# A change to a kernel

A Trainium2 kernel in raw Bass. Each change is traced through the code before it is run; then its result is given, and at the end why.

## The inputs

From the reference program:

~~~python
D_MODEL = 2048
BATCH = 1
SEQ = 256
DEPTH = 1
D_MIX = D_MODEL
DA_WIDTH = D_MIX // 2
DA_HEADS = 8
DA_V_DIM = DA_WIDTH // DA_HEADS
DA_HEAD_DIM = DA_V_DIM // 2
HG_WIDTH = D_MIX - DA_WIDTH
HG_HEADS = 8
HG_V_DIM = HG_WIDTH // HG_HEADS
HG_K_DIM = 128
HG_KEY_WIDTH = HG_HEADS * HG_K_DIM
HG_CHUNK = 64
SPLIT_SIZES = (DA_WIDTH, DA_WIDTH, DA_WIDTH, HG_KEY_WIDTH, HG_KEY_WIDTH, HG_WIDTH, HG_WIDTH)
D_IN = sum(SPLIT_SIZES)
Q_BLOCK = 128
NUM_BUCKETS = 32
MAX_DISTANCE = 128
N_MEM = 256
MEM_HEADS = 4
MEM_HEAD_DIM = D_MODEL // MEM_HEADS
D_FF = 5632
CONV_WIDTH = 3
EPS = 1e-6
CHUNK = 64
HEAD_DIM = 128
D_MIX_2 = D_MODEL
W_A = 6 * HEAD_DIM
W_B = 6 * HEAD_DIM
N_POOL_GROUPS = 4
POOL_WINDOWS = (2, 4, 8, 16)
G_C = HEAD_DIM
W_C = N_POOL_GROUPS * G_C
D_IN_TOT = 3 * W_A + 2 * W_B + W_C
K_SHORT = 3
K_CONFORMER = 31
K_FFN = 3
RMS_EPS = 1e-6
LN_EPS = 1e-5
_drawn_inputs = setup_inputs
def setup_inputs(seed=0):
    out = dict(first_inputs(seed))
    for name, value in second_inputs(seed + 1).items():
        if name != "x":
            out[name + "_2"] = value
    return out
def setup_inputs(seed=0):
    import zlib
    import numpy as np
    out = dict(_drawn_inputs(seed))
    spreads = {}
    factors = {'lam_q1': 8.0,
     'norm_mem_w': 4.077,
     'mem_kv_norm_w': 2.868,
     'conv_b': 3.121,
     'conv_b_bias_2': 6.047,
     'ln_b_bias_2': 8.0,
     'conv_ffn_bias_2': 7.009}
    for name, (base, spread) in spreads.items():
        noise = np.random.default_rng([zlib.crc32(name.encode()), seed]).standard_normal(out[name].shape)
        drawn = base * np.exp(spread * noise) if base else spread * noise
        out[name] = __import__('jax').numpy.asarray(drawn.astype(out[name].dtype))
    for name, factor in factors.items():
        out[name] = (out[name] * factor).astype(out[name].dtype)
    return out
~~~

## The kernel

This version passes the check below. Parts that the changes do not touch are left out, as marked.

~~~python
import concourse.bass as bass
from concourse import mybir
from collections import namedtuple
from contextlib import ExitStack, contextmanager
F32 = mybir.dt.float32
F32R = mybir.dt.float32r
U32 = mybir.dt.uint32
ALU = mybir.AluOpType
ACT = mybir.ActivationFunctionType
AX = mybir.AxisListType.X
P = 128
TOK = 256
# ... lines 13 to 22 left out
WB = 768
SLOTS = 4
CW = 1024
BANK = 512
EPS = 1e-6
LN_EPS = 1e-5
NEG = -1e30
BIAS_SCALE = 8.0
LAM_INIT = 0.2
WINDOWS = (2, 4, 8, 16)
NREL = 384
UPAD = 2
PPAD = 16
GPAD = CONF_TAPS - 1
GEMMS = [
    ("hg_fm", 8, 2, KT, False, "dve"), ("hg_i", 8, 1, KT, True, "act"), ("da_fm", 8, 2, KT, False, "dve"),
    ("da_v", 8, 1, KT, True, "act"), ("hg_g", 8, 1, KT, False, "dve"), ("mem_k", 8, 2, KT, False, "dve"),
    ("mem_v", 8, 2, KT, True, "act"), ("out", 8, 2, KT, False, "x"), ("mem_q", 8, 2, KT, False, "dve"), ("mem_o", 8, 2, KT, False, "x"),
    ("up", 4, 22, KT, False, "dve"), ("down", 4, 4, FT, False, "x"), ("conf", 4, 3, KT, False, "dve"),
    ("pool", 4, 1, KT, False, "dve"), ("gated", 6, 3, KT, False, "dve"), ("out_2", 4, 4, KT, True, "dve"),
    ("up_2", 4, 22, KT, False, "dve"), ("down_2", 4, 4, FT, True, "dve"),
# ... lines 44 to 51 stand in the diff
def parts_of(name, b):
    parts, chunk, tile = [], 0, 0
    for n, kind in enumerate(PARTS.get((name, b), "")):
        chunks, tiles = {"Q": (4, 2), "F": (8, 4)}[kind]
        free = parts[n - 2].tile // 2 + parts[n - 2].tiles // 2 if n >= 2 else 0
        parts.append(Part(kind, chunk, chunks, tile, tiles, 2 * (n % 2), free))
        chunk, tile = chunk + chunks, tile + tiles
    return parts
def pieces_of(name, b):
    return [Piece(part.kind, part.bank + i, part.chunk + part.chunks) for part in parts_of(name, b) for i in range(part.tiles // 2)]
class Gemm:
    pass
def plan():
    found, chunk, block = {}, 0, 0
    evac = {"act": 0, "dve": 0, "x": 0}
    for name, tiles, blocks, kt, token_major, reader in GEMMS:
        g = Gemm()
        g.name, g.tiles, g.blocks, g.kt, g.token_major, g.reader = name, tiles, blocks, kt, token_major, reader
        g.chunks = kt * tiles // 8
        g.first_chunk = chunk
        g.first_block = block
        g.banks = tiles // 2
        g.first_evac = evac[reader]
        g.before = found[GEMMS[len(found) - 1][0]] if found else None
# ... lines 76 to 82 left out
STATS = [("hg_fm", 0), ("mem_k", 1), ("mem_q", 0), ("up", 1), ("conf", 0), ("up_2", 1)]
STD_END = [2, 4, 5, 6, 8, 9]
def sum_banks(gemms):
    return [3 + 4 * ((gemms[name].first_block + (n not in (3, 5))) % 2) for n, (name, _) in enumerate(STATS)]
GROUPS = [
    ("in", 8, False), ("mem", 8, False), ("mix_h", 4, True), ("mix_a", 4, True), ("mem_q", 8, False),
    ("mem_o", 8, False), ("up", 8, False), ("down", FT, True), ("in_2", 8, False),
    ("pool", 2, False), ("gated", 3, True), ("conf", 3, False), ("up_2", 8, False), ("down_2", FT, True),
# ... lines 91 to 111 left out
PCOL = {}
# ... lines 113 to 148 left out
def build(nc, A):
    GM, NCHUNK = plan()
# ... lines 151 to 153 left out
    with ctx:
# ... lines 155 to 292 left out
        mturned, mp_t_done, mpv_done = sem("mturned"), sem("mp_t_done"), sem("mpv_done")
        conv_read, silu_done = sem("conv_read"), sem("silu_done")
        first_kept, up_scaled, tap_made = sem("first_kept"), sem("up_scaled"), sem("tap_made")
        conf_used, pool_made, pool_mixed = (sem(n) for n in ("conf_used", "pool_made", "pool_mixed"))
        ln_src, ln_mean, ln_centred, ln_sq, ln_var, ln_std, ln_scaled, ln_read = (
            sem(n) for n in ("ln_src", "ln_mean", "ln_centred", "ln_sq", "ln_var", "ln_std", "ln_scaled", "ln_read"))
        stored, kk_ready, x_reloaded = sem("stored"), sem("kk_ready"), sem("x_reloaded")
        block = ctx.enter_context(nc.Block())
        LAST_STORES = (3, 0, 2), (5, 2, 2), (7, 4, 2), (8, 6, 1), (9, 7, 1)
        def end_bank(t, q):
            return y_bank(GM["down_2"], 2 * t + q // 2, q % 2)
        def attention_steps(slots):
            return {k: t for t, k in enumerate(slots)}
        HOSTS = ("mem_k", 0), ("mem_k", 1), ("mem_v", 0), ("mem_v", 1)
        HOST_PE = [4, 6, 8, 10, 12, 14, 15]
        HOST_EW = [c + 2 for c in HOST_PE]
        def results(parity, i):
            return ps[:, 4 * parity + i].rearrange("p (a t) -> p a t", a=2)
        QUARTERS = [(name, b, i) for name, tiles, blocks, kt, token_major, reader in GEMMS if reader == "dve" and tiles == 8
                    for b in range(blocks) for i, p in enumerate(pieces_of(name, b)) if p.kind == "Q"]
        def quarter(parity, piece):
# ... lines 314 to 321 stand in the diff
            return [k - SLOTS] if slots is None else slots.get(k, ())
        def run_product(eng, g, split, piece, first=None, extra=None, also=None, slots=None, loops=()):
            base = g.first_chunk // SLOTS
            per = g.chunks // SLOTS
            def one(b, parity):
                static = isinstance(b, int)
                for k in range(SLOTS, g.chunks + SLOTS):
                    if not (g.name == "down_2" and static and b == g.blocks - 1 and k >= g.chunks):
                        split(base + per * b + k // SLOTS, k % SLOTS)
                    if static and b == 0:
                        if first:
                            first(k)
                    else:
                        for i in late_pieces(g, b - 1, k, slots):
                            piece(b - 1, i, 1 - parity)
                    if static:
                        for i in own_pieces(g, b, k):
                            piece(b, i, parity)
                    if also:
                        also(b, k)
                    if extra and static and b == g.blocks - 1:
                        extra(k)
            one(0, g.first_block % 2)
            last = g.blocks - 1 if extra or also else g.blocks
            pairs = (last - 1) // 2
            if pairs < 2 or also:
                pairs = 0
            if pairs:
                par0 = (g.first_block + 1) % 2
                with eng.Fori(0, pairs) as m:
                    with ExitStack() as inner:
                        for steps, count in loops:
                            inner.enter_context(steps.loop(m, pairs, 2 * count))
                        for d in range(2):
                            one(2 * m + (1 + d), (par0 + d) % 2)
            for b in range(1 + 2 * pairs, g.blocks):
                one(b, (g.first_block + b) % 2)
        def run_halves(eng, g, split, pieces, first, extra=None, loops=()):
            def one(b, parity, before=None):
                static = isinstance(b, int)
                for k in range(SLOTS, g.chunks + SLOTS):
                    if static:
                        split(*divmod(g.first_chunk + g.chunks * b + k, SLOTS))
                    else:
                        split(g.first_chunk // SLOTS + g.chunks // SLOTS * b + k // SLOTS, k % SLOTS)
                    if static and b == 0:
                        first(k)
                    else:
                        pieces(*(divmod(b - 1, 2) if static else before), k, 1 - parity)
                    if extra and static and b == g.blocks - 1:
                        extra(k)
            pairs = (g.blocks - 2) // 2 if loops is not None else 0
            for b in range(2):
                one(b, (g.first_block + b) % 2)
            if pairs:
                with eng.Fori(0, pairs) as m:
                    with ExitStack() as inner:
                        for steps, count in loops:
                            inner.enter_context(steps.loop(m, pairs, 2 * count))
                        for d in range(2):
                            one(2 * m + (2 + d), (g.first_block + d) % 2, (m + d, 1 - d))
            for b in range(2 + 2 * pairs, g.blocks):
                one(b, (g.first_block + b) % 2)
# ... lines 385 to 391 left out
        def half_end(g, chunks):
            return [max(n for n, (of, _) in enumerate(chunks) if of == h) for h in range(4)]
# ... lines 394 to 397 left out
        def tail(g, piece, at=None):
            last, parity = g.blocks - 1, (g.first_block + g.blocks - 1) % 2
            def go(k):
                for i in late_pieces(g, last, k, at):
                    piece(last, i, parity)
            return go
        def by_slot(fn, k0, pairs):
            def go(k):
                if 0 <= k - k0 < len(pairs):
                    fn(pairs[k - k0])
            return go
        def both(*fns):
            def go(k):
                for fn in fns:
                    fn(k)
            return go
# ... lines 414 to 420 left out
        LEVEL_HOST = [("da_fm", 0)] * 3 + [("da_fm", 1)] * 3 + [("da_v", 0)]
        def level_banks(level):
            return host_banks(LEVEL_HOST[level])
        KDEC_BANKS, REC_BANKS, HG_BANKS, DA_BANKS = (host_banks(h) for h in (("da_fm", 0), ("da_v", 0), ("hg_g", 0), ("out", 0)))
        def memory_banks(turn):
            return host_banks(("mem_q", 1)) if turn == 0 else host_banks(("mem_o", 0))
# ... lines 427 to 434 left out
        def _(sp):
            first_source = 16 * SOURCES["hg_fm"]
# ... lines 437 to 492 left out
            for n, (h, rows) in enumerate(OUT_2_CHUNKS):
# ... lines 494 to 497 left out
            half_blocks(GM["up_2"])
# ... lines 499 to 505 left out
        def _(pool):
            late = slice(PCOL["conv_w"], PCOL["conv_a_w_2"])
            pool.wait_ge(x_loaded[2], 16)
            for early in (slice(PCOL["norm_mix_w"] + KT, late.start), slice(late.stop, NPAR)):
                pool.dma_start(par[:, early], A["params"][:, early]).then_inc(params_loaded, 16)
# ... lines 511 to 556 left out
            pool.dma_start(par[:, late], A["params"][:, late]).then_inc(late_params, 16)
# ... lines 558 to 584 left out
            pool.wait_ge(chunk_used, GM["up_2"].end_chunk)
            pool.dma_start(w_row[1][:, :], row_dram[2 * KT:3 * KT].rearrange("k p -> (k p)").partition_broadcast(P)).then_inc(row_loaded, 16)
        @block.scalar
        def _(act):
# ... lines 589 to 600 left out
            def keep_quarters(g, dst):
                def piece(b, i, parity):
                    if (g.name, b, i) not in QUARTERS:
                        return
                    p = pieces_of(g.name, b)[i]
                    act.wait_ge(chunk_used, g.first_chunk + g.chunks * b + p.chunks)
                    if (g.name, b) == ("da_fm", 1):
# ... lines 608 to 610 left out
            hg_keep = keep_quarters(GM["hg_fm"], lambda b, i: hg_q[:, 2 * i:2 * i + 2])
            da_keep = keep_quarters(GM["da_fm"], lambda b, i: (da_q, da_k)[b][:, 2 * i:2 * i + 2])
            gate_keep = keep_quarters(GM["hg_g"], lambda b, i: hg_gate[:, 2 * i:2 * i + 2])
            mk_keep = keep_quarters(GM["mem_k"], lambda b, i: mk[:, 8 * b + 2 * i:8 * b + 2 * i + 2])
            mq_keep = keep_quarters(GM["mem_q"], lambda b, i: mq[:, 8 * b + 2 * i:8 * b + 2 * i + 2])
# ... lines 616 to 638 left out
            mem_pair = lambda j: round_pair(j, mem_x, of_weight("mem_kv_norm_w"), lambda j: act.wait_ge(mem_loaded, 16) if j == 0 else None)
            mq_pair = lambda j: round_pair(j, x, of_weight("norm_mem_w"), of_x(0))
            up_pair = lambda j: round_pair(j, x, of_weight("norm_ffn_w"), of_x(1))
            in_2_pair = lambda j: round_pair(j, x, lambda t: w_pair[:, 1, t:t + 1], of_x(2))
            up_2_pair = lambda j: round_pair(j, x, of_weight("norm_ffn_pre_2"), of_x(4))
            def square_pairs(v, turn, slots=(8, ((0, 1), (2, 3), (4, 5), (6, 7)))):
                def go(q):
                    for j in q:
                        act.wait_ge(x_updated, 8 * v + j + 1)
                        if turn > 1:
                            act.wait_ge(sum_done, (2, 3, 5)[turn - 2] + 1)
                        nc.scalar.activation(sq_all[:, j], x[:, 2 * j:2 * j + 2], ACT.Square).then_inc(pair_squared, 1)
                return by_slot(go, *slots)
# ... lines 652 to 693 left out
            def beside_f(b, k):
                if (b, k) == (1, 17):
                    bias_out()
                if (b, k) == (1, 6):
                    act.wait_ge(dve_evac, GM["hg_fm"].first_evac + 4)
# ... lines 699 to 702 left out
            run_product(act, GM["hg_fm"], split, hg_keep, both(by_slot(in_pair_and_square, SLOTS, (2, None, 3, None, 4, None, 5, None, 6, 7)), at_slot(14, exponents),
                                                               at_slot(14, rows_out), at_slot(18, in_root)), also=beside_f)
# ... lines 705 to 719 left out
            run_product(act, GM["hg_i"], split, nothing, tail(GM["hg_fm"], hg_keep), also=beside_i)
# ... lines 721 to 732 left out
            run_product(act, GM["da_fm"], split, da_keep, tail(GM["hg_i"], v_hg_out, PAIRS_AT_ONCE), also=beside_da)
# ... lines 734 to 737 left out
                for j in range(4):
                    act.wait_ge(head_mean, 4 * n + j + 1)
                    steps.inc(nc.scalar.activation(scaled[:, 2 * j:2 * j + 2], ps[:, bank0 + j].rearrange("p (a t) -> p a t", a=2), ACT.Ln,
                                                   scale=1.0 / P, bias=cc("eps", 0, 1)))
                for j in range(4):
                    steps.wait()
                    nc.scalar.activation(scaled[:, 2 * j:2 * j + 2], scaled[:, 2 * j:2 * j + 2], ACT.Exp, scale=-0.5).then_inc(head_rstd, 1)
            def head_hi(j, out, at0, stage):
                act.wait_ge(operand_src, SRC[stage] + j + 1)
                nc.scalar.activation(op_hi[:, at0 + 2 * j:at0 + 2 * j + 2], out[:, 2 * j:2 * j + 2], ACT.Copy).then_inc(operand_hi, 1)
            def rec_out(j):
                act.wait_ge(rec_done, j + 1)
                if j == 0:
                    act.wait_ge(level_mm, 7)
                nc.scalar.activation(r_e[:, 2 * j:2 * j + 2], ps[:, REC_BANKS + j].rearrange("p (a t) -> p a t", a=2), ACT.Copy).then_inc(rec_copied, 1)
                head_square(j, r_j, r_e, (rec_copied, j + 1))
            def beside_da_v(b, k):
                if k in (17, 18):
                    rec_out(2 * k - 34)
                    rec_out(2 * k - 33)
# ... lines 758 to 764 stand in the diff
                nk = P * (qb + 1)
                for m in range(2):
                    nc.scalar.activation(logit[:, item % 2, m, 0:nk], logit[:, item % 2, m, 0:nk], ACT.Exp,
                                         scale=1.0 / BIAS_SCALE, bias=small[:, 8 + 4 * (item % 2) + m:9 + 4 * (item % 2) + m],
                                         accum_out=small[:, 16 + 4 * (item % 2) + m:17 + 4 * (item % 2) + m]).then_inc(probs_done, 1)
            def turn_out(item, bank0):
                qb = item % 2
                act.wait_ge(attn_turned, item + 1)
                if item >= 2:
                    act.wait_ge(av_done, item - 1)
                nk = P * (qb + 1)
                nc.scalar.activation(attn_t[:, item % 2, 0:nk], ps[:, bank0 + 2, 0:nk], ACT.Copy).then_inc(attn_t_done, 1)
            def head_out(h, bank0):
                act.wait_ge(av_done, 2 * h + 2)
                nc.scalar.activation(da_o[:, h], ps[:, bank0 + 3, 0:TOK], ACT.Copy).then_inc(da_copied, 1)
            def attention(host, k):
                if k not in HOST_EW:
                    return
                t, item, bank0 = HOST_EW.index(k), 4 * host, host_banks(HOSTS[host])
                if 2 <= t < 6:
                    turn_out(item + t - 2, bank0)
                if t < 4:
                    probs(item + t)
                if t in (4, 6):
                    head_out((item + t - 4) // 2, bank0)
            def beside_mem_k(b, k):
                attention(b, k)
                if (b, k) == (0, 6):
                    act.wait_ge(dve_evac, GM["hg_g"].end_evac)
# ... lines 794 to 800 stand in the diff
                    for j in range(4):
                        head_square(j, da_sq, da_o, (da_copied, 2 * j + 2))
            mv_out = take_token_major(GM["mem_v"], lambda b, i: mv[i // 2][:, CW * b + (i % 2) * BANK:CW * b + (i % 2 + 1) * BANK], 1)
            run_product(act, GM["mem_v"], split, mv_out, tail(GM["mem_k"], mk_keep), slots=PAIRS_AT_ONCE, also=beside_mem_v,
                        extra=by_slot(lambda j: head_hi(j, r_j, 0, "mix_h"), 12, range(4)))
            def mix_a_hi():
                for j in range(4):
# ... lines 808 to 814 stand in the diff
                    it = 4 * turn + t - 2
                    h, qb = divmod(it, 2)
                    act.wait_ge(mturned, it + 1)
                    if h >= 2:
                        act.wait_ge(mpv_done, 2 * (h - 1))
                    nc.scalar.activation(mp_t[:, h % 2, :, qb * P:(qb + 1) * P],
                                         ps[:, bank0 + 1, 0:TOK].rearrange("p (k t) -> p k t", k=2), ACT.Copy).then_inc(mp_t_done, 1)
                if t < 4:
                    item = 4 * turn + t
                    act.wait_ge(mneg_done, item + 1)
                    nc.scalar.activation(mp[:, item % 2], ps[:, bank0, 0:TOK], ACT.Exp, scale=M_SCALE,
                                         bias=small[:, 8 + item % 2:9 + item % 2],
                                         accum_out=small[:, 16 + item % 2:17 + item % 2]).then_inc(mprobs_done, 1)
                if t in (4, 6):
                    for j in range(2):
                        q = 2 * (2 * turn + (t - 4) // 2) + j
                        act.wait_ge(mpv_done, q + 1)
                        nc.scalar.activation(op_hi[:, 2 * q:2 * q + 2], ps[:, bank0 + 2 + j].rearrange("p (a t) -> p a t", a=2), ACT.Copy).then_inc(operand_hi, 1)
            run_product(act, GM["mem_q"], split, mq_keep,
# ... lines 834 to 840 stand in the diff
                def keep(b, kind, parity):
                    block_done(g, 2 * b + kind)
                    act.wait_ge(conv_read, read0 + 2 * b + kind)
                    first, _ = two_sums(parity, 0, 4)
                    nc.scalar.activation(up[:, :, UPAD:UPAD + TOK], first, ACT.Copy).then_inc(first_kept, 1)
                def taps(b, kind):
                    buf = (cg, cv)[kind]
                    act.wait_ge(up_scaled, turn * g.blocks + 2 * b + kind + 1)
                    if kind == 0:
                        act.wait_ge(operand_src, s0 + 4 * b)
                    else:
                        act.wait_ge(operand_ready, q0 + 4 * b)
                    for t in range(4):
                        ins = nc.scalar.activation(buf[:, t], up[:, t, UPAD:UPAD + TOK], ACT.Identity,
                                                   scale=par[:, bass.ds(PCOL[w] + 4 * FT + kind * FT + t + 4 * b, 1)],
                                                   bias=par[:, bass.ds(PCOL[bname] + kind * FT + t + 4 * b, 1)])
                    ins.then_inc(tap_made, 1)
                def gate(b):
                    act.wait_ge(conv_read, read0 + 2 * b + 1)
                    nc.scalar.activation(cg[:, :], cg[:, :], ACT.Silu).then_inc(silu_done, 1)
                def high(b):
                    act.wait_ge(operand_src, s0 + 4 * b + 4)
                    nc.scalar.activation(g_hi[:, bass.ds(4 * b, 4)], cv[:, :], ACT.Copy).then_inc(operand_hi, 4)
                def pieces(b, kind, k, parity):
# ... lines 865 to 871 left out
                    if kind == 0 and k == (11 if at_first else 10):
                        gate(b)
# ... lines 874 to 877 left out
            gate = feed_forward(GM["up"], GM["down"], 0, 3, "conv_w", "conv_b")
            run_halves(act, GM["up"], split, gate, both(by_slot(up_pair, SLOTS, range(4, 8)), square_pairs(1, 2)))
            run_halves(act, GM["down"], split, lambda b, kind, k, parity: None, last_pieces(GM["up"], gate), extra=by_slot(in_2_pair, 14, range(6)), loops=None)
# ... lines 881 to 898 left out
            run_product(act, GM["conf"], split, nothing, by_slot(in_2_pair, SLOTS + 1, range(6, 8)), also=beside_conf)
            run_product(act, GM["pool"], split, nothing, both(at_slot(SLOTS, lambda: conf_gate(2)), at_slot(SLOTS + 2, lambda: first_tap(2))))
# ... lines 901 to 918 left out
            run_product(act, GM["gated"], split, nothing, also=beside_gated)
# ... lines 920 to 976 left out
            y_root(0, 1)
            def half_pair(t):
                if t == 0:
                    act.wait_ge(half_added, 1)
                else:
                    act.wait_ge(x_updated, 8 * 4 + 1)
                ts = slice(t * P, (t + 1) * P)
                for e in range(2):
                    ins = nc.scalar.activation(op_hi[:, e, ts], x[:, e, ts], ACT.Copy, scale=pc("norm_ffn_pre_2", e))
                ins.then_inc(half_rounded if t == 0 else operand_hi, 1)
            y_scale(out_2, 0, 1, 0, 1)
            half_pair(0)
            y_scale(out_2, 0, 1, 1, 2)
            half_pair(1)
            late_split(0)
            y_scale(out_2, 0, 1, 2, 4)
            up_2_pair(1)
            y_scale(out_2, 0, 1, 4, 6)
            late_split(1)
            up_2_pair(2)
            y_scale(out_2, 0, 1, 6, 8)
# ... lines 998 to 1004 stand in the diff
            y_square(down_2, 1, 3, 0)
            y_root(1, 0)
            y_scale(down_2, 1, 0, 0, 6)
            y_scale(down_2, 1, 0, 6, 8)
            y_square(down_2, 1, 3, 1)
            y_root(1, 1)
            for pair in range(0, 8, 2):
                y_scale(down_2, 1, 1, pair, pair + 2)
        @block.vector
        def _(dve):
            steps = Steps(dve, dve_steps)
            upd = Steps(dve, x_updated)
            STT = nc.vector.scalar_tensor_tensor
            TT = nc.vector.tensor_tensor
            TS = nc.vector.tensor_scalar
            def split(u, s):
                dve.wait_ge(hi_rounded, SLOTS * u + (s + 1))
                TT(w_lo[:, s], raw[:, s], w_hi[:, s].bitcast(F32), ALU.subtract).then_inc(chunk_split, 1)
            def nothing(b, i, parity):
                pass
            def block_done(g, b):
                dve.wait_ge(chunk_used, g.first_chunk + g.chunks * b + g.chunks)
            def piece_done(g, b, i):
                dve.wait_ge(chunk_used, g.first_chunk + g.chunks * b + pieces_of(g.name, b)[i].chunks)
            def add_to_x(g):
                def piece(b, i, parity):
                    if (g.name, b) in PARTS:
                        p = pieces_of(g.name, b)[i]
                        t = x[:, 8 * b + 2 * i:8 * b + 2 * i + 2]
                        piece_done(g, b, i)
                        if p.kind == "F":
# ... lines 1036 to 1049 left out
            def take(g, dst, slot):
                def piece(b, i, parity):
                    if (g.name, b) in PARTS:
                        p, t = pieces_of(g.name, b)[i], dst(b, i)
                        piece_done(g, b, i)
                        if p.kind == "F":
# ... lines 1056 to 1086 left out
            mem_pair = low_pair("mem", mem_x, of_weight("mem_kv_norm_w"))
            mq_pair = low_pair("mem_q", x, of_weight("norm_mem_w"))
            up_pair = low_pair("up", x, of_weight("norm_ffn_w"))
            in_2_pair = low_pair("in_2", x, lambda t: w_pair[:, 1, t:t + 1])
            up_2_pair = low_pair("up_2", x, of_weight("norm_ffn_pre_2"))
# ... lines 1092 to 1141 left out
            hg_out = take(GM["hg_fm"], lambda b, i: (r_kk, hg_q)[b][:, 2 * i:2 * i + 2], 0)
# ... lines 1143 to 1162 left out
            run_product(dve, GM["hg_fm"], split, hg_out,
                        both(by_slot(lambda j: None if j is None else in_pair(j), SLOTS, (2, None, 3, None, 4, None, 5, None, 6, 7)), at_slot(13, scalars), at_slot(15, scalars_on),
                             at_slot(19, lambda: inverse_root(0, True))), slots=PAIRS_AT_ONCE, also=beside_f)
# ... lines 1166 to 1198 left out
            def beside_i(b, k):
# ... lines 1200 to 1212 left out
                if k == 14:
                    dve.wait_ge(dve_evac, GM["hg_fm"].end_evac)
# ... lines 1215 to 1217 left out
            run_product(dve, GM["hg_i"], split, nothing, tail(GM["hg_fm"], hg_out, PAIRS_AT_ONCE), also=beside_i)
# ... lines 1219 to 1227 left out
            da_out = take(GM["da_fm"], lambda b, i: (da_q, da_k)[b][:, 2 * i:2 * i + 2], 0)
            run_product(dve, GM["da_fm"], split, da_out, slots=four, also=beside_da)
# ... lines 1230 to 1239 left out
                ins.then_inc(state_made, 1)
            def beside_da_v(b, k):
                if k == 9:
                    keep(6)
                if k == 12:
                    make_state(0)
                    make_state(1)
                if k == 14:
                    make_state(2)
            run_product(dve, GM["da_v"], split, nothing, tail(GM["da_fm"], da_out, four), also=beside_da_v)
            normed = [0]
            def head_norm(src, out, weight, scaled, n):
                for j in range(4):
                    dve.wait_ge(head_rstd, 4 * n + j + 1)
                    sl = slice(2 * j, 2 * j + 2)
                    ins = STT(out[:, sl], src[:, sl], weight, scaled[:, sl], ALU.mult, ALU.mult)
                    if n:
                        ins.then_inc(operand_src, 1)
                    else:
                        normed[0] = steps.inc(ins)
            def head_low(j, out, at0, stage):
# ... lines 1261 to 1267 stand in the diff
                dve.wait_ge(logits_done, item + 1)
                if item == 0:
                    dve.wait_ge(bias_made, 4)
                if item >= 2:
                    dve.wait_ge(attn_done, item - 1)
                h = item // 2
                lg = logit[:, item % 2, :, 0:nk]
                t = steps.inc(TT(lg, ps[:, bank0:bank0 + 2, 0:nk],
                                 spread(bias[:, h, TOK - nk:TOK], 2), ALU.add))
                steps.wait(t)
                c = 8 + 4 * (item % 2)
                t = steps.inc(nc.vector.reduce_max(small[:, c + 2:c + 4], lg, AX))
                steps.wait(t)
                TS(small[:, c:c + 2], small[:, c + 2:c + 4], -1.0 / BIAS_SCALE, None, ALU.mult).then_inc(negmax_done, 1)
            def softmax_mix(item):
                qb = item % 2
                nk = P * (qb + 1)
                dve.wait_ge(probs_done, 2 * item + 2)
                c = 16 + 4 * (item % 2)
                t = steps.inc(nc.vector.reciprocal(small[:, c + 2:c + 4], small[:, c:c + 2]))
# ... lines 1288 to 1303 left out
                    softmax_mix(item + t - 1)
            GATE_AT = [(0, 15), (0, 18), (0, 19), (1, 5)]
            def beside_mem_k(b, k):
                attention(b, k)
                if (b, k) in GATE_AT:
                    dve.wait_ge(gate_act, 2)
                    j = GATE_AT.index((b, k))
                    if j == 0:
                        steps.wait(normed[0])
                    sl = slice(2 * j, 2 * j + 2)
                    TT(r_j[:, sl], r_j[:, sl], hg_gate[:, sl], ALU.mult).then_inc(operand_src, 1)
                if (b, k) == (0, 9):
                    inverse_root(1, True)
            mk_out = take(GM["mem_k"], lambda b, i: mk[:, 8 * b + 2 * i:8 * b + 2 * i + 2], 1)
            run_product(dve, GM["mem_k"], split, mk_out, slots=PAIRS_AT_ONCE, also=beside_mem_k,
                        first=both(tail(GM["hg_g"], gate_out, PAIRS_AT_ONCE), by_slot(mem_pair, SLOTS, range(4, 8))))
            run_product(dve, GM["mem_v"], split, nothing, tail(GM["mem_k"], mk_out, PAIRS_AT_ONCE), also=lambda b, k: attention(2 + b, k),
                        extra=by_slot(lambda j: head_low(j, r_j, 0, "mix_h"), 12, range(4)))
            def mix_a_low():
                for j in range(4):
                    head_low(j, da_sq, 8, "mix_a")
# ... lines 1325 to 1331 stand in the diff
                    item = 4 * turn + t
                    dve.wait_ge(mlogits_done, item + 1)
                    if item >= 2:
                        dve.wait_ge(mnormed, item - 1)
                    n = steps.inc(nc.vector.reduce_max(small[:, 12 + item % 2:13 + item % 2], ps[:, bank0, 0:TOK], AX))
                    steps.wait(n)
                    TS(small[:, 8 + item % 2:9 + item % 2], small[:, 12 + item % 2:13 + item % 2], -M_SCALE, None, ALU.mult).then_inc(mneg_done, 1)
                if 1 <= t < 5:
                    it = 4 * turn + t - 1
                    dve.wait_ge(mprobs_done, it + 1)
                    n = steps.inc(nc.vector.reciprocal(small[:, 20 + it % 2:21 + it % 2], small[:, 16 + it % 2:17 + it % 2]))
                    steps.wait(n)
                    TS(mp[:, it % 2], mp[:, it % 2], small[:, 20 + it % 2:21 + it % 2], None, ALU.mult).then_inc(mnormed, 1)
                if t in (4, 6):
                    for j in range(2):
                        q = 2 * (2 * turn + (t - 4) // 2) + j
                        rest_of(op_hi[:, 2 * q:2 * q + 2], op_lo[:, 2 * q:2 * q + 2], ps[:, bank0 + 2 + j].rearrange("p (a t) -> p a t", a=2), READY["mem_o"] + q)
            mq_out = take(GM["mem_q"], lambda b, i: mq[:, 8 * b + 2 * i:8 * b + 2 * i + 2], 0)
            run_product(dve, GM["mem_q"], split, mq_out, slots=PAIRS_AT_ONCE,
                        first=both(tail(GM["out"], add_to_x(GM["out"]), PAIRS_AT_ONCE), by_slot(mq_pair, SLOTS, range(4, 8)), at_slot(15, lambda: inverse_root(2))),
# ... lines 1352 to 1358 stand in the diff
                def col(tap, kind, t, b):
                    return par[:, bass.ds(PCOL[w] + (2 * tap + kind) * FT + t + 4 * b, 1)]
                def gather(b, kind, parity):
                    dve.wait_ge(first_kept, turn * g.blocks + 2 * b + kind + 1)
                    _, second = two_sums(parity, 0, 4)
                    TT(up[:, :, UPAD:UPAD + TOK], up[:, :, UPAD:UPAD + TOK], second, ALU.add).then_inc(dve_evac, 2)
                def scale(b, kind):
                    dve.wait_ge(dve_evac, g.first_evac + 4 * b + 2 * kind + 2)
                    TT(up[:, :, UPAD:UPAD + TOK], up[:, :, UPAD:UPAD + TOK], spread(rstd[:, 1], 4), ALU.mult).then_inc(up_scaled, 1)
                ts = {}
                def conv(b, kind, tap):
                    buf = (cg, cv)[kind]
                    if tap:
                        dve.wait_ge(tap_made, turn * g.blocks + 2 * b + kind + 1)
                    for t in range(4):
                        if tap == 0:
                            steps.wait(ts[t])
                        ins = STT(buf[:, t], up[:, t, tap:tap + TOK], col(tap, kind, t, b), buf[:, t], ALU.mult, ALU.add)
                        if tap:
                            ts[t] = steps.inc(ins)
                        elif t == 3:
# ... lines 1380 to 1410 left out
            run_halves(dve, GM["up"], split, conv, both(tail(GM["mem_o"], add_to_x(GM["mem_o"]), PAIRS_AT_ONCE), by_slot(up_pair, SLOTS + 1, range(4, 8)),
# ... lines 1412 to 1424 left out
            run_halves(dve, GM["down"], split, add_two, last_pieces(GM["up"], conv), extra=by_slot(in_2_pair, 14, range(6)), loops=None)
# ... lines 1426 to 1474 left out
            run_product(dve, GM["conf"], split, nothing, also=beside_conf,
                        first=both(last_pieces(GM["down"], add_two), by_slot(in_2_pair, SLOTS + 1, range(6, 8)),
                                   at_slot(10, margins)))
            run_product(dve, GM["pool"], split, nothing,
                        both(at_slot(SLOTS, lambda: conf_out(2)), at_slot(SLOTS + 1, lambda: conf_glu(2)),
# ... lines 1480 to 1573 left out
            run_product(dve, GM["gated"], split, nothing, also=beside_gated)
# ... lines 1575 to 1613 left out
            whole(out_2, (at_slot(SLOTS, lambda: gated_out(2)), at_slot(SLOTS + 1, lambda: gated_conv(2)), at_slot(SLOTS + 3, lambda: gated_low(2)),
                          lambda n: some_taps({4: 3, 5: 3, 9: 3, 10: 3}.get(n, 4)) if n < 11 else None, at_slot(13, ln_centre), at_slot(16, ln_scale),
                          at_slot(18, ln_low), by_slot(final_norm_pair, 19, range(8)), weighing_beside(out_2, 0, half_end(out_2, OUT_2_CHUNKS))), keep_back)
# ... lines 1617 to 1623 left out
            def half_low(t):
                dve.wait_ge(*((half_rounded, 1) if t == 0 else (operand_hi, READY["up_2"] + 1)))
# ... lines 1626 to 1640 left out
            up_2_pair(1)
            add_pair(2)
            late_split(1)
            up_2_pair(2)
            add_pair(3)
            late_split(2)
            up_2_pair(3)
            add_pair(4)
            conv, zeros = feed_forward(GM["up_2"], GM["down_2"], 1, 5, "conv_ffn_w_2", "conv_ffn_bias_2")
            run_halves(dve, GM["up_2"], split, conv, both(by_slot(up_2_pair, SLOTS, range(4, 8)), by_slot(add_pair, SLOTS, range(5, 8)),
                                                          at_slot(9, zeros)), loops=((steps, 4),))
            whole(down_2, (last_pieces(GM["up_2"], conv), weighing_beside(down_2, 1, half_end(down_2, DOWN_2_CHUNKS))), down_2.chunks * down_2.blocks)
# ... lines 1653 to 1669 left out
        def _(pe):
# ... lines 1671 to 1674 left out
            def product(g, hi, lo, ready, at=None):
                def one_part(b, parity, part):
# ... lines 1677 to 1679 left out
                    for c in range(part.chunk, part.chunk + part.chunks):
# ... lines 1681 to 1688 left out
                        if part.kind == "F":
# ... lines 1690 to 1765 left out
            def product_halves(g, both, ready, at=None, peeled=2, sequence=TWO_TILES):
                def one(b, parity):
# ... lines 1768 to 1773 left out
                    for c in range(g.chunks):
# ... lines 1775 to 1780 left out
                        for kind, row, t in sequence:
                            k = 2 * c + row
                            cs = slice((4 * row + t) * P, (4 * row + t + 1) * P)
                            if kind == HI:
                                last = mm(ps[:, 4 * parity + t], w_hi[:, s, cs], both[:, k].rearrange("p a t -> p (a t)"), k == 0, False)
                            else:
                                last = mm(ps[:, 4 * parity + t, TOK:2 * TOK], w_lo[:, s, cs], both[:, k, 0], False, k == g.kt - 1)
# ... lines 1788 to 1819 left out
            def beside_first(b, c):
                if (b, c) == (1, 7):
                    pe.wait_ge(table_loaded, 48)
                    pe.wait_ge(dve_evac, GM["hg_fm"].first_evac + 4)
# ... lines 1824 to 1848 left out
            product(GM["hg_fm"], op_hi, op_lo, halves("in"), beside_first)
# ... lines 1850 to 1898 left out
            def beside_da(b, c):
# ... lines 1900 to 1904 left out
                if (b, c) == (1, 6):
                    pe.wait_ge(dve_evac, GM["da_fm"].first_evac + 4)
                if (b, c) in LEVEL_PE:
                    level_product(LEVEL_PE[b, c])
            def beside_da_v(b, c):
                if c == 0:
                    pe.wait_ge(level_kept, 6)
                if c == 6:
                    pe.wait_ge(dve_evac, GM["da_fm"].end_evac)
# ... lines 1914 to 1928 left out
            product(GM["da_fm"], op_hi, op_lo, halves("in"), beside_da)
            product(GM["da_v"], op_hi, op_lo, halves("in"), beside_da_v)
            product(GM["hg_g"], op_hi, op_lo, halves("in"), beside_hg_g)
# ... lines 1932 to 1972 left out
            def beside_mem_k(b, c):
                if (b, c) == (0, 0):
                    pe.wait_ge(head_rstd, 4)
                if (b, c) == (0, 5):
                    pe.wait_ge(dve_evac, GM["hg_g"].end_evac)
# ... lines 1978 to 1989 left out
            product(GM["mem_k"], op_hi, op_lo, halves("mem"), beside_mem_k)
# ... lines 1991 to 2007 left out
            def mvalues(h, bank0):
                pe.wait_ge(mp_t_done, 2 * h + 2)
                for j in range(2):
                    q = 2 * h + j
                    if q >= 2:
                        pe.wait_ge(operand_ready, READY["mem_o"] + q - 1)
# ... lines 2014 to 2018 left out
            def memory_attention(turn, t):
                bank0, item = memory_banks(turn), 4 * turn
                if t == 0:
                    past, b = order[GM["mem_q"].first_block + turn]
                    pe.wait_ge(evacs[past.reader], past.first_evac + past.banks * (b + 1))
                    pe.wait_ge(dve_evac, GM["mem_k"].end_evac)
# ... lines 2025 to 2034 left out
            def beside_mem_o(b, c):
                if (b, c) == (0, 0):
                    pe.wait_ge(operand_ready, READY["mem_o"] + 4)
                if b == 0 and c in MEM_PE:
                    memory_attention(1, MEM_PE.index(c))
            product(GM["mem_q"], op_hi, op_lo, halves("mem_q"), beside(2, more=beside_mem_q))
            product(GM["mem_o"], op_hi, op_lo, halves("mem_o"), beside_mem_o)
# ... lines 2042 to 2085 left out
            def product_tokens(g, hi, lo, chunks, ready, at=None):
                ends = half_end(g, chunks)
                by_token = len(chunks) - BY_TOKEN[g.name]
                def rows(n, t):
# ... lines 2090 to 2092 left out
                    first = n == min(i for i, (of, _) in enumerate(chunks) if of == h)
# ... lines 2094 to 2100 left out
                for n, (h, pair) in enumerate(chunks):
# ... lines 2102 to 2158 left out
            def beside_up_2():
                sums_at = beside_up(GM["up_2"], 5)
                def at(b, c):
# ... lines 2162 to 2164 left out
                    for j in {1: (4, 5), 3: (6, 7)}.get(c, ()) if b == 0 else ():
                        pe.wait_ge(operand_ready, READY["up_2"] + j - 3)
# ... lines 2167 to 2170 left out
            product_halves(GM["up_2"], op, halves("up_2"), beside_up_2(), 4, TWO_TILES)
# ... lines 2172 to 2256 left out
~~~

## The check

Each version is built for the chip and then run in the instruction-level simulator with its race detector on. The run must end, and the outputs must be finite and agree with the reference within bounds. A version can fail by a data race, a semaphore race, a deadlock, NaN or inf, wrong values, a read of memory that it has not written, or a refusal by the build. The simulator fills memory that was never written with NaN and refuses most reads of bytes that still belong to an earlier tile.

## Change 1, to the kernel above

~~~diff
--- before.py
+++ after.py
@@ -44,8 +44,8 @@
 ]
 SOURCES = {"hg_fm": 4, "hg_i": 3, "da_fm": 0, "da_v": 2, "hg_g": 6, "mem_k": 9, "mem_v": 11, "out": 7, "mem_q": 13, "mem_o": 15}
 PARTS = {
-    ("hg_fm", 1): "QQQQ", ("da_fm", 0): "QQQQ", ("da_fm", 1): "QQQQ", ("hg_g", 0): "QQF", ("mem_k", 0): "FQQ", ("mem_k", 1): "QQQQ",
-    ("out", 1): "QQF", ("mem_q", 1): "QQF", ("mem_o", 1): "QQF",
+    ("hg_fm", 1): "QQQQ", ("da_fm", 0): "QQQQ", ("da_fm", 1): "QQQQ", ("hg_g", 0): "QQQQ", ("mem_k", 0): "FQQ", ("mem_k", 1): "QQQQ",
+    ("out", 1): "QQQQ", ("mem_q", 1): "QQF", ("mem_o", 1): "QQQQ",
 }
 Part = namedtuple("Part", "kind chunk chunks tile tiles bank free")
 Piece = namedtuple("Piece", "kind bank chunks")
@@ -314,8 +314,8 @@
             banks = ps[:, 4 * parity + piece.bank:4 * parity + piece.bank + 2]
             return banks[:, :, 0:TOK], banks[:, :, TOK:2 * TOK]
         def own_pieces(g, b, k):
-            late = lambda p: p.kind == "F" and p.chunks < g.chunks
-            return [i for i, p in enumerate(pieces_of(g.name, b)) if p.chunks + SLOTS + late(p) == k and p.chunks < g.chunks]
+            early = lambda p: p.kind == "F" and p.chunks < g.chunks
+            return [i for i, p in enumerate(pieces_of(g.name, b)) if p.chunks + SLOTS - early(p) == k and p.chunks < g.chunks]
         def late_pieces(g, b, k, slots):
             if (g.name, b) in PARTS:
                 return [i for i, p in enumerate(pieces_of(g.name, b)) if k == SLOTS and p.chunks == g.chunks]
@@ -758,7 +758,7 @@
             run_product(act, GM["da_v"], split, nothing, tail(GM["da_fm"], da_keep), also=beside_da_v)
             run_product(act, GM["hg_g"], split, gate_keep,
                         both(tail(GM["da_v"], v_da_out, PAIRS_AT_ONCE), at_slot(9, lambda: head_roots(r_f, 0, HG_BANKS))),
-                        extra=by_slot(mem_pair, 12, range(4)))
+                        extra=by_slot(mem_pair, 16, range(4)))
             def probs(item):
                 qb = item % 2
                 act.wait_ge(negmax_done, item + 1)
@@ -794,7 +794,7 @@
                     nc.scalar.activation(hg_gate[:, :, :], hg_gate[:, :, :], ACT.Silu).then_inc(gate_act, 1)
                 if (b, k) == (0, 8):
                     root(1, True)
-            run_product(act, GM["mem_k"], split, mk_keep, by_slot(mem_pair, SLOTS, range(4, 8)), also=beside_mem_k)
+            run_product(act, GM["mem_k"], split, mk_keep, both(tail(GM["hg_g"], gate_keep), by_slot(mem_pair, SLOTS, range(4, 8))), also=beside_mem_k)
             def beside_mem_v(b, k):
                 attention(2 + b, k)
                 if (b, k) == (1, 18):
@@ -808,7 +808,7 @@
                     head_hi(j, da_sq, 8, "mix_a")
             run_product(act, GM["out"], split, nothing,
                         both(tail(GM["mem_v"], mv_out, PAIRS_AT_ONCE), at_slot(6, lambda: head_roots(da_rs, 1, DA_BANKS)), at_slot(8, mix_a_hi)),
-                        extra=by_slot(mq_pair, 12, range(4)))
+                        extra=by_slot(mq_pair, 16, range(4)))
             def memory_attention(turn, t):
                 bank0 = memory_banks(turn)
                 if 2 <= t < 6:
@@ -834,7 +834,7 @@
                         both(by_slot(mq_pair, SLOTS, range(4, 8)), square_pairs(0, 1), at_slot(14, lambda: root(2))),
                         extra=lambda k: memory_attention(0, HOST_EW.index(k)) if k in HOST_EW else None)
             run_product(act, GM["mem_o"], split, nothing, lambda k: memory_attention(1, MEM_EW.index(k)) if k in MEM_EW else None,
-                        extra=by_slot(up_pair, 12, range(4)))
+                        extra=by_slot(up_pair, 16, range(4)))
             def feed_forward(g, gd, turn, n, w, bname):
                 q0, s0 = READY[gd.name], SRC[gd.name]
                 read0 = turn * (g.blocks + 1) + 1
@@ -998,7 +998,7 @@
             late_split(2)
             up_2_pair(3)
             gate = feed_forward(GM["up_2"], GM["down_2"], 1, 5, "conv_ffn_w_2", "conv_ffn_bias_2")
-            run_halves(act, GM["up_2"], split, gate, both(by_slot(up_2_pair, SLOTS + 1, range(4, 8)), square_pairs(4, 3, (9, ((0, 1, 2), (3, 4, 5), (6, 7))))))
+            run_halves(act, GM["up_2"], split, gate, both(by_slot(up_2_pair, SLOTS + 1, range(4, 8)), square_pairs(4, 3, (8, ((0, 1), (2, 3, 4), (5, 6, 7))))))
             total = down_2.chunks * down_2.blocks
             whole(down_2, (last_pieces(GM["up_2"], gate), squares_beside(down_2, 1, half_end(down_2, DOWN_2_CHUNKS)),
                            at_slot(total - 2, lambda: load_table(ACT.Sqrt))), total)
@@ -1261,7 +1261,7 @@
                 rest_of(op_hi[:, at0 + 2 * j:at0 + 2 * j + 2], op_lo[:, at0 + 2 * j:at0 + 2 * j + 2], out[:, 2 * j:2 * j + 2], READY[stage] + j)
             gate_out = take(GM["hg_g"], lambda b, i: hg_gate[:, 2 * i:2 * i + 2], 0)
             run_product(dve, GM["hg_g"], split, gate_out, at_slot(11, lambda: head_norm(r_e, r_j, pc("hg_norm_w"), r_f, 0)),
-                        extra=by_slot(mem_pair, 12, range(4)))
+                        extra=by_slot(mem_pair, 16, range(4)))
             def softmax_top(item, bank0):
                 qb = item % 2
                 nk = P * (qb + 1)
@@ -1325,7 +1325,7 @@
                 dve.wait_ge(x_reloaded, 16)
             run_product(dve, GM["out"], split, add_to_x(GM["out"]), slots=four,
                         first=both(at_slot(7, lambda: head_norm(da_o, da_sq, small[:, 7:8], da_rs, 1)), at_slot(8, mix_a_low)),
-                        extra=by_slot(mq_pair, 12, range(4)))
+                        extra=by_slot(mq_pair, 16, range(4)))
             def memory_attention(turn, t):
                 bank0 = memory_banks(turn)
                 if t < 4:
@@ -1352,7 +1352,7 @@
                         extra=lambda k: memory_attention(0, HOST_EW.index(k)) if k in HOST_EW else None)
             run_product(dve, GM["mem_o"], split, add_to_x(GM["mem_o"]), slots=four,
                         first=both(tail(GM["mem_q"], mq_out, {4: (0, 1, 2, 3)}), lambda k: memory_attention(1, MEM_EW.index(k)) if k in MEM_EW else None),
-                        extra=by_slot(up_pair, 12, range(4)))
+                        extra=by_slot(up_pair, 16, range(4)))
             def feed_forward(g, gd, turn, n, w, bname):
                 q0 = READY[gd.name]
                 read0 = turn * (g.blocks + 1) + 1
~~~

### Trace

1. The hunks, in order.
 - `PARTS`: `hg_g` 0, `out` 1 and `mem_o` 1 go from QQF to QQQQ. This touches PSUM banks 0-3 of each block's parity, `QUARTERS` and the evacuation pieces.
 - `own_pieces`: an early F piece moves from `chunks + 5` to `chunks + 3`.
 - Scalar `hg_g`: `mem_pair` 0-3 move from slots 12-15 to 16-19 (`op_hi`).
 - Scalar `mem_k`: gains `tail(GM["hg_g"], gate_keep)`.
 - Scalar `out` and `mem_o`: `mq_pair` and `up_pair` start at 16.
 - Scalar `up_2`: squares at slots 8, 9, 10, grouped (0,1), (2,3,4), (5,6,7), writing `sq_all`.
 - Vector `hg_g`, `out`, `mem_o`: low pairs start at 16 (`op_lo`).

2. Part arithmetic. QQF gives parts ending at chunks 4, 8, 16, at banks 0, 2, 0, with pieces Q, Q, F, F ending at 4, 8, 16, 16. QQQQ gives ends 4, 8, 12, 16, banks 0, 2, 0, 2, and `free` 0, 0, 1, 2 by `parts[n - 2].tile // 2 + parts[n - 2].tiles // 2`. Both forms have four pieces, each covering two tiles. `g.banks` is 4, so four evacuations per block still match `end_evac`. The destination slices `2 * i:2 * i + 2` cover tiles 0-7 either way.

3. Which trips evacuate the new pieces? With 16 chunks, `own_pieces` gives Q pieces at k = 8, 12, 16, and k runs from 4 to 19. The fourth piece has `p.chunks == g.chunks` and goes to `late_pieces` at k = 4 of the next product. For `hg_g` the vector side already has `tail(GM["hg_g"], gate_out, PAIRS_AT_ONCE)` in `mem_k`. A block in `PARTS` ignores the slot table, so all late work is at k = 4.

4. Does the scalar side keep the fourth quarter of `hg_g`? `QUARTERS` now lists (hg_g,0,2) and (hg_g,0,3), since its reader is "dve" and it has 8 tiles. The scalar stream does pieces 0, 1, 2 at k = 8, 12, 16, and the added tail does piece 3 at `mem_k` k = 4. The first `mem_k` quarter of block 0 comes at k = 16, so the order equals the order of `QUARTERS`. The whole `hg_gate` Silu is at (0,6), behind `act.wait_ge(dve_evac, GM["hg_g"].end_evac)`. The vector part of piece 3 runs at its own k = 4 and needs only the scalar k = 4. That needs `mem_k` chunk 0 used and nothing from the Silu. No cycle appears.

5. `out` and `mem_o` have reader "x", so they add nothing to `QUARTERS`, and their scalar callbacks are `nothing`. The vector pieces 0, 1, 2 run at 8, 12, 16. Piece 3 runs in `tail(GM["out"], add_to_x(...))` or the `mem_o` tail at k = 4. The x pairs appear in order 4, 5, 6, 7, which is what `x_updated` counts. The body of the Q branch is left out, but the same branch already served pieces 0 and 1 of these blocks.

6. Do the early pairs overwrite operands still in use? In QQQQ one chunk carries two tiles and four rows of k. The last part is chunks 12-15, and chunk 12 reads rows 0-3, which are pairs 0 and 1. At slot 16 the split fills ring slot 0, which held chunk 12, so chunk 12 has been used. Pair 0 then writes rows 0-1. Slot 17 follows chunk 13 (rows 4-7) and writes rows 2-3. Slot 18 follows chunk 14 and writes rows 4-5, and slot 19 follows chunk 15 and writes rows 6-7. Each row is dead by then. The old start of 12 would have overwritten rows that QQQQ reads again, so the move is required for all three products. All six places, scalar and vector, were moved. Pairs 4-7 follow in the next product at k = 4-7 (the vector pairs of `up` at k = 5-8), when every chunk of the old product is used.

7. Can the next product starve on late pairs? Slots 16-19 depend only on chunks 12-15 of the old product. `mem_k` 0 begins with F, where chunk c reads pair c. Pairs 0-3 exist before k = 4, and pair 4 is made at k = 4 once chunk 0 is used. `up` has the same shape, with vector pairs at SLOTS + 1: pair 4 at k = 5 needs chunk 1 used, which needs pair 1 only. `mem_q` 0 reads one row per chunk and is looser. Of `mq_pair` 4-7, pair 7 gets its x from the vector tail at k = 4, placed before the vector `mq_pair`.

8. The early F piece exists only in `mem_k` 0, with pieces 0 and 1 ending at 8. They move from k = 13 to k = 11. Split 11 refills ring slot 3, whose chunk 7 must be used, so `chunk_used` already covers 8 chunks. The bank data is finished. The scalar `keep` returns for F. The attention slots are 6, 8, 10, 12, 14, 16, 17 and the gate slots are 15, 18, 19, so k = 11 is clear. The third part (banks 0-1, `free` 2) gets its banks earlier than before.

9. Bank 3 is now live until the end of the changed blocks. Who else writes it? `sum_banks` puts the `mem_k` sum at bank 3 of the parity opposite `mem_k` 0, which is the parity of `hg_g`. The printed tensor wait at (0,5) is `pe.wait_ge(dve_evac, GM["hg_g"].end_evac)`, and `root(1, True)` is at (0,8). That fits a sum behind the wait. The sum's own line is left out.

10. The same question for `mem_q`: its sum goes to bank 3 of the parity of `out` 1. The squares are issued at k = 8-11, and k = 8 needs chunk 4 used. The vector tail of `out` runs at k = 4, before split 5. The Trainium skill's PSUM page says the vector queue is strict FIFO, and chunk 5 on the tensor engine needs split 5. A sum at c of 6 or later is therefore behind the evacuation. Squares that appear after chunk 4 make an earlier place useless. `beside` is left out, so this rests on that placement. For `up`, `n` = 3 gives the parity of `up` 0, not that of `mem_o` 1, so nothing changes.

11. Hosted attention in the `hg_g` banks: the vector k = 4 tail needs only chunk 4 rounded, so a tensor wait on `end_evac` after c = 4 is satisfiable. `memory_attention` at t = 0 waits for `past.first_evac + past.banks * (b + 1)`, and the counts are unchanged by step 2.

12. `up_2` squares: `add_pair` 5, 6, 7 run on the vector queue at k = 4, 5, 6. Slot 9 needs pair 4 and slot 10 needs pair 7, both earlier. The groups still cover 0-7 once each in order, so `pair_squared` totals 8. The `sum_done` guard is kept. Moving one slot sooner adds no dependency on later work.

13. Weight loading by parts on the sync queue is left out. `hg_fm` 1 and `da_fm` already use QQQQ, and no printed line names these blocks' QQF layout.

14. Weighing: the riskiest new access is the fourth quarter in banks 2-3 against the next product's hosted sum. It is closed for `mem_k` by the (0,5) wait, and for `mem_q` by split 5 behind the tail. The operand overwrite is closed by the start at slot 16, and the fourth gate quarter by the added tail. No fault follows from the printed lines, so the forecast is a pass, with some doubt from hidden tensor-side lines.

Verdict before the run: it passes the check (chance of passing: 83 in 100).

### Result

The version passed the check. It also gave the right result on a Trainium2 chip.

## Why change 1 passed

A near version deadlocked:

~~~text
DeadlockException: Deadlock detected!
simulate(): machine quiescent with 29 timeline(s) still parked — deadlock:
  core 0 I-10963: parked on SemWait { wait: SyncWait { sync_type: semaphore, id: 133, ant_name: Some("dve_evac"), wait_mode: sem_ge_imm, wait_value: Some(20), wait_reg: None }, receive_overhead_ns: 29 }
  core 0 I-2028: parked on SemWait { wait: SyncWait { sync_type: semaphore, id: 165, ant_name: Some("operand_ready"), wait_mode: sem_ge_imm, wait_value: Some(16), wait_reg: None }, receive_overhead_ns: 8 }
[cut]
~~~

From that version to this one:

~~~diff
--- before.py
+++ after.py
@@ -795,5 +795,5 @@
                 if (b, k) == (0, 8):
                     root(1, True)
-            run_product(act, GM["mem_k"], split, mk_keep, by_slot(mem_pair, SLOTS, range(4, 8)), also=beside_mem_k)
+            run_product(act, GM["mem_k"], split, mk_keep, both(tail(GM["hg_g"], gate_keep), by_slot(mem_pair, SLOTS, range(4, 8))), also=beside_mem_k)
             def beside_mem_v(b, k):
                 attention(2 + b, k)
~~~

`hg_g` block 0 becomes "QQQQ", so `QUARTERS` gains its third and fourth pieces, and both engines take part in evacuating each one. `own_pieces` reaches pieces 0, 1 and 2 at k = 8, 12 and 16. Piece 3 ends at chunk 16, equal to `g.chunks`, so only a tail in the next product can take it. The vector queue already had `tail(GM["hg_g"], gate_out, PAIRS_AT_ONCE)`. The scalar queue gets its half from `tail(GM["hg_g"], gate_keep)`.

The near version lacked exactly that tail. The earlier "dve" products count 8 (`hg_fm`) and 8 (`da_fm`), and `hg_g` adds 4, so `GM["hg_g"].end_evac` is 20. The message shows a wait on `dve_evac` at 20: it is the tensor engine's hosted attention wait at (0, 4), ahead of the waits on the same count in `beside_mem_k` at (0, 5) on the tensor engine and (0, 6) on the scalar engine. Likely the vector's piece 3 waited for the scalar's missing share, though the body of `take` is left out. The `operand_ready` wait at 16 is the full count of "in" (8) plus "mem" (8), likely stalled downstream.

The rule comes from the code: a quarter that ends at the last chunk of a "dve" product's last block needs a tail on both queues. In the kernel before the change, the last pieces of `hg_g` were of kind F, which `keep_quarters` skips.

The trace in hindsight. The forecast was right. Step 4 decided it: it found (hg_g,0,3) in `QUARTERS` and matched it to the added scalar tail at k = 4. Step 11 is false where it says the vector tail "needs only chunk 4 rounded". It also needs the 16 chunks of `hg_g` used and, as the near run indicates, the scalar's share of piece 3; step 4 had named that second need. The other recounted numbers hold.

Steps 5, 9, 10 and 13 rested on left-out lines: the Q branch, the place of the sums, `beside` and the weight loading. The pass settles these doubts for the simulator, and the correct chip result agrees for that run.

To carry over. When the last part of a product's last block changes from F to Q in this kernel, check that each queue sharing the quarter evacuation has a tail for the piece that ends at the last chunk, and that it precedes that queue's own wait for the block's full evacuation count.
